# Giving the output-DMA semaphores of the mLSTM head loop an initial count from vector memsets, and shifting every wait on them by one step

A Trainium2 kernel in raw Bass, reviewed for correctness before it was run.

## The reference

~~~python
import jax, jax.numpy as jnp
from jax import lax
import numpy as np
D_MODEL = 1024
BATCH = 1
SEQ = 1024
DEPTH = 1
DEC_BATCH = 8
DEC_SEQ = 8
PAST_LEN = 8192
PAGE_SIZE = 128
D_CONV = D_MODEL
CONV_WIDTH = 31
D_MLSTM = D_MODEL
N_HEADS = 4
HEAD_DIM = D_MLSTM // N_HEADS
CHUNK = 128
D_FF = 2816
N_MOD = 9
N_IN = 2 * D_CONV + 4 * D_MLSTM + 2 * D_MODEL + 2 * N_HEADS
EPS = 1e-6
kernel_name = 'hybrid_conv_mlstm_macaron_step'
def _rmsnorm(x, g):
    xf = x.astype(jnp.float32)
    y = xf * lax.rsqrt(jnp.mean(xf * xf, axis=-1, keepdims=True) + EPS)
    return (y * g.astype(jnp.float32)).astype(x.dtype)
def _layernorm(x, g, b):
    xf = x.astype(jnp.float32)
    mu = jnp.mean(xf, axis=-1, keepdims=True)
    var = jnp.mean(jnp.square(xf - mu), axis=-1, keepdims=True)
    y = (xf - mu) * lax.rsqrt(var + EPS)
    return (y * g.astype(jnp.float32) + b.astype(jnp.float32)).astype(x.dtype)
def _headnorm(h, g):
    y = h * lax.rsqrt(jnp.mean(h * h, axis=-1, keepdims=True) + EPS)
    return y * g.astype(jnp.float32)
def _swiglu(x, w_gate, w_up, w_down):
    return (jax.nn.silu(x @ w_gate) * (x @ w_up)) @ w_down
def _split_cols(p):
    sizes = (D_CONV, D_CONV, D_MLSTM, D_MLSTM, D_MLSTM, D_MLSTM, D_MODEL, D_MODEL, N_HEADS, N_HEADS)
    out, start = [], 0
    for s in sizes:
        out.append(p[..., start:start + s])
        start += s
    return out
def _causal_dwconv(u, buf, w, b):
    full = jnp.concatenate([buf.astype(u.dtype), u], axis=1)
    y = lax.conv_general_dilated(full, w[:, None, :].astype(u.dtype), window_strides=(1,), padding='VALID',
                                 dimension_numbers=('NWC', 'WIO', 'NWC'), feature_group_count=u.shape[-1])
    return y + b, full[:, -(CONV_WIDTH - 1):]
def _mlstm_chunkwise(q, k, v, ig, lf, C0, n0, m0, chunk):
    f32 = jnp.float32
    Bn, T, H, DK = q.shape
    nc = T // chunk
    q = q.astype(f32) * (DK ** -0.5)
    k, v, ig, lf = k.astype(f32), v.astype(f32), ig.astype(f32), lf.astype(f32)
    def to_chunks(a):
        return a.reshape((Bn, nc, chunk) + a.shape[2:]).swapaxes(0, 1)
    causal = jnp.tril(jnp.ones((chunk, chunk), dtype=bool))
    def step(carry, xs):
        C, n, m = carry
        qc, kc, vc, ic, fc = xs
        bcum = jnp.cumsum(fc, axis=1).transpose(0, 2, 1)
        ih = ic.transpose(0, 2, 1)
        dmat = bcum[:, :, :, None] - bcum[:, :, None, :] + ih[:, :, None, :]
        dmat = jnp.where(causal, dmat, -jnp.inf)
        inter = bcum + m[:, :, None]
        m_t = jnp.maximum(inter, jnp.max(dmat, axis=-1))
        w_intra = jnp.exp(dmat - m_t[..., None])
        w_inter = jnp.exp(inter - m_t)
        s = jnp.einsum('blhd,bshd->bhls', qc, kc) * w_intra
        num = jnp.einsum('bhls,bshe->blhe', s, vc) + jnp.einsum('bhl,bhed,blhd->blhe', w_inter, C, qc)
        den = jnp.sum(s, axis=-1) + w_inter * jnp.einsum('bhd,blhd->bhl', n, qc)
        den = jnp.maximum(jnp.abs(den), jnp.exp(-m_t))
        h = num / den.transpose(0, 2, 1)[..., None]
        b_last = bcum[:, :, -1]
        dec = b_last[:, :, None] - bcum + ih
        m_new = jnp.maximum(b_last + m, jnp.max(dec, axis=-1))
        a_prev = jnp.exp(b_last + m - m_new)
        ws = jnp.exp(dec - m_new[..., None])
        C_new = a_prev[..., None, None] * C + jnp.einsum('bhs,bshe,bshd->bhed', ws, vc, kc)
        n_new = a_prev[..., None] * n + jnp.einsum('bhs,bshd->bhd', ws, kc)
        return (C_new, n_new, m_new), h
    init = (C0.astype(f32), n0.astype(f32), m0.astype(f32))
    (C, n, m), hs = lax.scan(step, init, (to_chunks(q), to_chunks(k), to_chunks(v), to_chunks(ig), to_chunks(lf)))
    h = hs.swapaxes(0, 1).reshape(Bn, T, H, v.shape[-1])
    return h, C, n, m
def _layer(x, c, conv_buf, C0, n0, m0, chunk, w_ada, b_ada, norm_ffn1, w1_gate, w1_up, w1_down, norm_mix,
           w_in, b_in, w_dw, b_dw, ln_conv_g, ln_conv_b, w_conv_out, mh_norm, w_mlstm_out, w_out,
           norm_ffn2, w2_gate, w2_up, w2_down):
    Bn, T, _ = x.shape
    mod = jax.nn.silu(c) @ w_ada + b_ada
    sh1, sc1, g1, sh2, sc2, g2, sh3, sc3, g3 = [t[:, None, :] for t in jnp.split(mod, N_MOD, axis=-1)]
    h = _rmsnorm(x, norm_ffn1) * (1 + sc1) + sh1
    x = x + 0.5 * g1 * _swiglu(h, w1_gate, w1_up, w1_down)
    u = _rmsnorm(x, norm_mix) * (1 + sc2) + sh2
    p = u @ w_in + b_in
    ca, cg, q, k, v, o, ga, gb, ip, fp = _split_cols(p)
    glu = ca * jax.nn.sigmoid(cg)
    y, conv_new = _causal_dwconv(glu, conv_buf, w_dw, b_dw)
    a_out = jax.nn.silu(_layernorm(y, ln_conv_g, ln_conv_b)) @ w_conv_out
    heads = lambda t: t.reshape(Bn, T, N_HEADS, HEAD_DIM)
    hm, C, n, m = _mlstm_chunkwise(heads(q), heads(k), heads(v), ip, jax.nn.log_sigmoid(fp), C0, n0, m0, chunk)
    hm = _headnorm(hm, mh_norm).reshape(Bn, T, D_MLSTM).astype(x.dtype)
    b_out = (jax.nn.sigmoid(o) * hm) @ w_mlstm_out
    z = jax.nn.sigmoid(ga) * a_out + jax.nn.sigmoid(gb) * b_out
    x = x + g2 * (z @ w_out)
    h = _rmsnorm(x, norm_ffn2) * (1 + sc3) + sh3
    x = x + 0.5 * g3 * _swiglu(h, w2_gate, w2_up, w2_down)
    return x, conv_new, C, n, m
def setup_inputs(seed: int = 0) -> dict:
    key = jax.random.key(seed)
    keys = list(jax.random.split(key, 40))
    cnt = [0]
    def nrm(shape, scale):
        kk = keys[cnt[0]]
        cnt[0] += 1
        return scale * jax.random.normal(kk, shape, jnp.float32)
    L = DEPTH
    d_in = D_MODEL ** -0.5
    inp = {}
    inp['x_prompt'] = nrm((BATCH, SEQ, D_MODEL), 1.0)
    inp['x_sample'] = nrm((DEC_BATCH, DEC_SEQ, D_MODEL), 1.0)
    inp['c_prompt'] = nrm((BATCH, D_MODEL), 1.0)
    inp['c_sample'] = nrm((DEC_BATCH, D_MODEL), 1.0)
    inp['state_conv'] = nrm((L, DEC_BATCH, CONV_WIDTH - 1, D_CONV), 0.5)
    inp['state_C'] = nrm((L, DEC_BATCH, N_HEADS, HEAD_DIM, HEAD_DIM), 0.5)
    inp['state_n'] = nrm((L, DEC_BATCH, N_HEADS, HEAD_DIM), 0.5)
    inp['state_m'] = nrm((L, DEC_BATCH, N_HEADS), 0.5) + 1.0
    inp['w_ada'] = nrm((L, D_MODEL, N_MOD * D_MODEL), 0.5 * d_in)
    inp['b_ada'] = nrm((L, N_MOD * D_MODEL), 0.02)
    inp['norm_ffn1'] = 1.0 + nrm((L, D_MODEL), 0.02)
    inp['w1_gate'] = nrm((L, D_MODEL, D_FF), d_in)
    inp['w1_up'] = nrm((L, D_MODEL, D_FF), d_in)
    inp['w1_down'] = nrm((L, D_FF, D_MODEL), D_FF ** -0.5)
    inp['norm_mix'] = 1.0 + nrm((L, D_MODEL), 0.02)
    inp['w_in'] = nrm((L, D_MODEL, N_IN), d_in)
    inp['b_in'] = nrm((L, N_IN), 0.02).at[:, -N_HEADS:].add(jnp.linspace(3.0, 6.0, N_HEADS))
    inp['w_dw'] = nrm((L, CONV_WIDTH, D_CONV), CONV_WIDTH ** -0.5)
    inp['b_dw'] = nrm((L, D_CONV), 0.02)
    inp['ln_conv_g'] = 1.0 + nrm((L, D_CONV), 0.02)
    inp['ln_conv_b'] = nrm((L, D_CONV), 0.02)
    inp['w_conv_out'] = nrm((L, D_CONV, D_MODEL), D_CONV ** -0.5)
    inp['mh_norm'] = 1.0 + nrm((L, N_HEADS, HEAD_DIM), 0.02)
    inp['w_mlstm_out'] = nrm((L, D_MLSTM, D_MODEL), D_MLSTM ** -0.5)
    inp['w_out'] = nrm((L, D_MODEL, D_MODEL), d_in)
    inp['norm_ffn2'] = 1.0 + nrm((L, D_MODEL), 0.02)
    inp['w2_gate'] = nrm((L, D_MODEL, D_FF), d_in)
    inp['w2_up'] = nrm((L, D_MODEL, D_FF), d_in)
    inp['w2_down'] = nrm((L, D_FF, D_MODEL), D_FF ** -0.5)
    inp['final_norm'] = 1.0 + nrm((D_MODEL,), 0.02)
    return inp
def reference(x_prompt, x_sample, c_prompt, c_sample, state_conv, state_C, state_n, state_m,
              w_ada, b_ada, norm_ffn1, w1_gate, w1_up, w1_down, norm_mix, w_in, b_in, w_dw, b_dw,
              ln_conv_g, ln_conv_b, w_conv_out, mh_norm, w_mlstm_out, w_out, norm_ffn2, w2_gate, w2_up,
              w2_down, final_norm):
    f32 = jnp.float32
    bp, T = x_prompt.shape[0], x_prompt.shape[1]
    ts = x_sample.shape[1]
    yp, ys = x_prompt, x_sample
    conv_p, C_p, n_p, m_p = [], [], [], []
    conv_s, C_s, n_s, m_s = [], [], [], []
    for l in range(DEPTH):
        wl = (w_ada[l], b_ada[l], norm_ffn1[l], w1_gate[l], w1_up[l], w1_down[l], norm_mix[l], w_in[l], b_in[l],
              w_dw[l], b_dw[l], ln_conv_g[l], ln_conv_b[l], w_conv_out[l], mh_norm[l], w_mlstm_out[l], w_out[l],
              norm_ffn2[l], w2_gate[l], w2_up[l], w2_down[l])
        yp, cv, C, n, m = _layer(yp, c_prompt,
                                 jnp.zeros((bp, CONV_WIDTH - 1, D_CONV), x_prompt.dtype),
                                 jnp.zeros((bp, N_HEADS, HEAD_DIM, HEAD_DIM), f32),
                                 jnp.zeros((bp, N_HEADS, HEAD_DIM), f32),
                                 jnp.zeros((bp, N_HEADS), f32),
                                 min(CHUNK, T), *wl)
        conv_p.append(cv.astype(state_conv.dtype))
        C_p.append(C.astype(state_C.dtype))
        n_p.append(n.astype(state_n.dtype))
        m_p.append(m.astype(state_m.dtype))
        ys, cv, C, n, m = _layer(ys, c_sample, state_conv[l], state_C[l], state_n[l], state_m[l], ts, *wl)
        conv_s.append(cv.astype(state_conv.dtype))
        C_s.append(C.astype(state_C.dtype))
        n_s.append(n.astype(state_n.dtype))
        m_s.append(m.astype(state_m.dtype))
    y_prompt = _rmsnorm(yp, final_norm)
    y_sample = _rmsnorm(ys, final_norm)
    return (y_prompt, y_sample, jnp.stack(conv_p), jnp.stack(C_p), jnp.stack(n_p), jnp.stack(m_p),
            jnp.stack(conv_s), jnp.stack(C_s), jnp.stack(n_s), jnp.stack(m_s))
_drawn_inputs = setup_inputs
def setup_inputs(seed=0):
    import zlib
    import numpy as np
    out = dict(_drawn_inputs(seed))
    spreads = {}
    factors = {'norm_ffn1': 8.0,
     'b_dw': 8.0,
     'ln_conv_g': 200.0,
     'ln_conv_b': 200.0,
     'mh_norm': 200.0,
     'norm_ffn2': 22.686,
     'final_norm': 23.946}
    for name, (base, spread) in spreads.items():
        noise = np.random.default_rng([zlib.crc32(name.encode()), seed]).standard_normal(out[name].shape)
        drawn = base * np.exp(spread * noise) if base else spread * noise
        out[name] = __import__('jax').numpy.asarray(drawn.astype(out[name].dtype))
    for name, factor in factors.items():
        out[name] = (out[name] * factor).astype(out[name].dtype)
    return out
~~~

## The kernel before

This version passed the check below.

Parts that the change does not touch are left out, as marked.

~~~python
from contextlib import ExitStack, contextmanager
import numpy as np
import concourse.bass as bass
from concourse import mybir
from concourse.alu_op_type import AluOpType as ALU
ACT = mybir.ActivationFunctionType
F32 = mybir.dt.float32
F32R = mybir.dt.float32r
P = 128
D = 1024
KT = D // P
NP = 1024
NB, TB = 8, 8
NT = NP + NB * TB
GW = 364
GROUPS = [(0, GW), (GW, 2 * GW), (2 * GW, NT)]
W = 3 * GW
LP = NP - 2 * GW
FF = 2816
FT = FF // P
FG = FT // 2
NV = 9
CW = 31
PAST = CW - 1
H = 4
HD = D // H
CH = 128
NC = NP // CH
C1 = HD + 1
NMOD = 9
EPS = 1e-6
MASKED = -1e30
AB = 4
JOBS_FFN = 2 * FT + 8 * FG
JOBS_BEFORE_TAIL = 1 + JOBS_FFN + 1 + 1 + 8 * KT
MEANS_AFTER = (1, 4)
N_UNITS = 2 * (2 * FT + 2 * FG) + 8 * KT + 3 * KT
class Tally:
    def __init__(self):
        self.n, self.turn, self.per = 0, None, 0
    def __call__(self, more=0):
        n = self.n + more
        return n if self.turn is None else self.turn * self.per + n
    def add(self, k=1):
        self.n += k
        return self()
@contextmanager
def repeat(eng, times, *tallies):
    start = [t.n for t, _ in tallies]
    with eng.Fori(0, times) as turn:
        for t, per in tallies:
            t.turn, t.per = turn, per
        yield turn
        for (t, per), n in zip(tallies, start):
            assert t.n - n == per, (t.n - n, per)
    for (t, per), n in zip(tallies, start):
        t.turn, t.n = None, n + per * times
class Jobs:
    def __init__(self):
        self.job, self.unit, self.part = Tally(), Tally(), Tally()
    def slot(self):
        return self.job.n % 2
    def used(self, more=0):
        t = self.job
        n = (t.n + more) // 2
        return n if t.turn is None else t.turn * (t.per // 2) + n
    def _take(self, tally):
        tally.add()
# ... lines 69 to 73 left out
    def take_part(self):
        return self._take(self.part)
    def per(self, jobs, units, parts):
        return (self.job, jobs), (self.unit, units), (self.part, parts)
def trunk(nc, t_in, t_out):
    with ExitStack() as ctx:
# ... lines 80 to 89 left out
        TILE = W * 4
# ... lines 91 to 108 left out
        ada = place("ada", [P, AB, D], F32, r_s)
        b_cur = place("b_cur", [P, 2, W], F32, r_s)
        th = place("th", [P, 2, W], F32, r_s + 2 * TILE)
        r_z = at[0]
        glu = own("glu", [P, 2, PAST + NP])
        glus = own("glus", [P, 2, NB, PAST + TB])
        st = own("st", [P, 3, 2, C1])
        c_cur = own("c_cur", [P, 2, C1])
        ktok = own("ktok", [P, HD])
        vaug = own("vaug", [P, C1])
# ... lines 119 to 165 left out
        slots = ctx.enter_context(nc.psum_tensor("slots", [P, 2, 3, 512], F32))
        bank_x = ctx.enter_context(nc.psum_tensor("bank_x", [P, 512], F32))
        bank_y = ctx.enter_context(nc.psum_tensor("bank_y", [P, 512], F32))
        x_keep = nc.dram_tensor("x_keep", (P, KT, W), F32, kind="Internal").ap()
        b_keep = nc.dram_tensor("b_keep", (H, P, 2, W), F32, kind="Internal").ap()
        ga_keep = nc.dram_tensor("ga_keep", (KT, P, W), F32, kind="Internal").ap()
        gb_keep = nc.dram_tensor("gb_keep", (KT, P, W), F32, kind="Internal").ap()
        def sem(name):
            return ctx.enter_context(nc.semaphore(name))
# ... lines 175 to 189 left out
        head_ready, d_ready, rd_ready, r_ready, hs_ready = (sem(n) for n in ("head_ready", "d_ready", "rd_ready", "r_ready", "hs_ready"))
        st_in, st_out = [sem(f"st_in{i}") for i in range(3)], [sem(f"st_out{i}") for i in range(3)]
        c_out, m_out, b_out = sem("c_out"), sem("m_out"), sem("b_out")
        m_ready = sem("m_ready")
        th_out = [sem("th_out0"), sem("th_out1")]
        taps_done, glus_in, conv_out = sem("taps_done"), sem("glus_in"), [sem("conv_out0"), sem("conv_out1")]
        b_back = [sem("b_back0"), sem("b_back1")]
# ... lines 197 to 216 left out
        PIECES = pieces()
# ... lines 218 to 225 left out
        def _(sp):
            unit, batch = Tally(), Tally()
            def load_unit():
                slot = unit.n % 2
                if unit.n >= 2:
                    sp.wait_ge(w_split, unit(-1))
                n = unit()
                src = t_in["w_units"][n] if unit.turn is None else t_in["w_units"][bass.ds(n, 1)].rearrange("o p n -> p (o n)")
                sp.dma_start(w_raw[:, slot, :], src).then_inc(w_in[slot], 16)
                unit.add()
            def load_ada():
                for j in range(AB):
                    if batch.n >= 1:
                        sp.wait_ge(ada_used, (batch() - 1) * AB + j + 1)
                    n = batch() * AB + j
                    src = t_in["ada_units"][n] if batch.turn is None else t_in["ada_units"][bass.ds(n, 1)].rearrange("o p n -> p (o n)")
                    sp.dma_start(ada[:, j, :], src).then_inc(ada_in[j], 16)
                batch.add()
# ... lines 244 to 273 left out
                sp.dma_start(glus[:, t, :, 0:PAST], t_in["state_conv"][t]).then_inc(glus_in, 16)
            sp.wait_ge(wg_cleared, 1)
            sp.dma_start(wg_raw[:, :, 0:4], t_in["w_if"][:, :, 0:4]).then_inc(gate_w_in, 16)
            sp.dma_start(wg_raw[:, :, 32:36], t_in["w_if"][:, :, 4:8]).then_inc(gate_w_in, 16)
            for _ in range(2):
                load_unit()
            with repeat(sp, H - 1, (unit, 16)):
                for _ in range(16):
                    load_unit()
            for _ in range(12):
                load_unit()
            tail = Jobs()
            tail.job.n = JOBS_BEFORE_TAIL
            reads = []
            for m in range(KT):
                reads.append(tail.take_unit()[::2])
                if m in MEANS_AFTER:
                    tail.take_part()
            def load_gate(n):
                src = (gb_keep if n < KT else ga_keep)[n % KT]
                if n >= 2:
                    if n - 2 < KT:
                        sp.wait_ge(slot_free[reads[n - 2][0]], reads[n - 2][1])
                    else:
                        sp.wait_ge(z_done, n - 1 - KT)
                sp.dma_start(th[:, n % 2, :], src).then_inc(g_back[n % 2], 16)
            load_unit()
            load_unit()
            sp.wait_ge(b_out, 16 * H)
            for k in range(KT):
                if k >= 2:
                    sp.wait_ge(b_ready, k - 1)
                sp.dma_start(b_cur[:, k % 2, :], b_keep[k // 2, :, k % 2, :]).then_inc(b_back[k % 2], 16)
            for s in range(2):
                sp.wait_ge(th_out[s], 16 * KT)
            load_gate(0)
            load_gate(1)
            for n in range(2 * KT):
                load_unit()
                if n + 2 < 2 * KT:
                    load_gate(n + 2)
            sp.wait_ge(unit_done, unit.n - 2)
            for k in range(KT):
                sp.dma_start(x[:, k, :], x_keep[:, k, :]).then_inc(x_back[k], 16)
            for _ in range(KT - 2):
                load_unit()
            for _ in range(4):
                load_unit()
            with repeat(sp, FG - 1, (unit, 6)):
                for _ in range(6):
                    load_unit()
            load_unit()
            load_unit()
            assert unit.n == N_UNITS, (unit.n, N_UNITS)
            for k in range(KT):
                sp.wait_ge(out_ready, k + 1)
                sp.dma_start(t_out["y"][k], work[:, 4 + k % 4, 0:NT]).then_inc(out_done[k % 4], 16)
            for n in range(4):
                sp.wait_ge(out_done[n], 16 * KT // 4)
            for t in range(2):
                sp.wait_ge(conv_out[t], 16 * KT)
            sp.wait_ge(m_out, 16)
        @block.gpsimd
        def _(pool):
            unit = Tally()
            pool.memset(ident[:], 0.0).then_inc(tables, 1)
            pool.memset(mask[:], 0.0).then_inc(tables, 1)
# ... lines 341 to 346 left out
            def split(slot, first):
                pool.wait_ge(w_in[slot], (unit() - slot) * 8 + 16)
                if not first:
                    pool.wait_ge(unit_done, unit(-1))
                pool.tensor_tensor(w_hi[:, slot, :], w_raw[:, slot, :], one[:].to_broadcast([P, D]), ALU.mult).then_inc(w_hi_done, 1)
# ... lines 352 to 361 left out
        def _(pe):
            jobs, batch = Jobs(), Tally()
            hid = Tally()
            xu, yu = Tally(), Tally()
            steps, heads = Tally(), Tally()
            sts = [Tally() for _ in range(3)]
            def open_slot():
                s = jobs.slot()
# ... lines 370 to 378 left out
            def project(hi, lo, ready=None, base=0, between=None):
# ... lines 380 to 382 left out
                for k in range(KT):
                    if ready is not None:
                        pe.wait_ge(ready, base + k + 1)
                    last = three_passes(s, lambda w: w[:, u, k * P:(k + 1) * P], hi, lo, k, KT)
# ... lines 387 to 407 left out
            def modulate(bank):
                if batch.turn is not None or batch.n >= 2:
                    same = 1 if batch.turn is None and bank != "last" else 0
                    pe.wait_ge(ada_free, batch(-same))
                b = bank_y if bank == "y" else bank_x
# ... lines 413 to 426 left out
            def ffn(p, ada_too):
# ... lines 428 to 432 left out
                extra = [(batch, 1)] if ada_too else []
                with repeat(pe, FG - 1, *jobs.per(12, 6, 6), (hid, 2), *extra):
                    project(u_hi, u_lo)
                    project(u_hi, u_lo)
# ... lines 437 to 483 left out
            def piece(kind, i, stage):
                if i < 0:
                    return
                a, L = seg(kind, i)
                mem = c_cur if kind == "p" else st[:, i % 3]
                pe.wait_ge(x_free, xu())
                if stage == 0:
# ... lines 491 to 501 left out
                elif stage == 1:
                    if kind == "s":
                        pe.wait_ge(st_in[i % 3], 16 * sts[i % 3](1))
                        sts[i % 3].add()
                    if kind == "s":
                        pe.wait_ge(y_free, yu())
# ... lines 508 to 532 left out
            def section_b(n_units):
                s = jobs.slot()
                for more in (0, 1):
                    pe.wait_ge(slot_free[(s + more) % 2], jobs.used(more))
                pe.wait_ge(head_ready, heads.add())
                pe.wait_ge(x_free, xu())
                pe.matmul(bank_x[:, 0:NC + NB], ones[:], apm[:], start=True, stop=True).then_inc(x_full, 1)
# ... lines 540 to 544 left out
                            piece(*PIECES[(n * KT + k) * each + i])
                    project(u_hi, u_lo, between=between)
                piece("s", NB - 1, 3)
            sx = [(sts[0], 3), (sts[1], 3), (sts[2], 2)]
            with repeat(pe, H - 1, *jobs.per(16, 16, 0), (xu, 65), (yu, 48), (steps, 16), (heads, 1), *sx):
                section_a()
                section_b(8)
            section_a()
            section_b(4)
            for m in range(KT):
                project(u_hi, u_lo, b_ready if m == 0 else None)
                if m == MEANS_AFTER[0]:
                    reduce_features(a_tmp[:, 5], y_cent, 1)
                if m == MEANS_AFTER[1]:
                    reduce_features(b_cur[:, 0], ysq_added, KT)
            for m in range(KT):
                project(a_hi, a_lo, a_ready if m == 0 else None)
            for m in range(KT):
                project(u_hi, u_lo, z_ready if m == 0 else None)
            reduce_features(ss, sq_added, 3 * KT)
            ffn(2, False)
            reduce_features(ss, sq_added, 4 * KT)
        @block.scalar
        def _(act):
            jobs = Jobs()
            sqs = Tally()
            xu, yu = Tally(), Tally()
            steps = Tally()
            outs = [Tally(), Tally()]
            taps = Tally()
            sts, stores = [Tally() for _ in range(3)], [Tally() for _ in range(3)]
            heads = Tally()
            def squares(p):
                for k in range(KT):
                    if p > 0:
                        act.wait_ge(x_final, (p - 1) * KT + k + 1)
                    elif k == 0:
                        act.wait_ge(x_in, 32)
                    if sqs.n >= 2:
                        act.wait_ge(sq_added, sqs(-1))
                    act.activation(sq[k % 2][:, 0:NT], x[:, k, 0:NT], ACT.Square).then_inc(sq_done, 1)
                    sqs.add()
            def root(dst):
                s, done, _ = jobs.take_part()
                act.wait_ge(part_done, done)
                act.activation(tile3(dst), bank3(s), ACT.Sqrt, bias=eps[:, 0:1]).then_inc(slot_free[s], 1)
            def norm(p):
                squares(p)
                root(rstd)
                sh = mods[:, 3 * p * KT:(3 * p + 1) * KT, :]
                for k in range(KT):
                    act.wait_ge(t_ready, p * KT + k + 1)
                    act.activation(u_hi[:, k, 0:NP], tn[k % 2][:, 0:NP], ACT.Identity, bias=sh[:, k, 0:1])
                    act.activation(u_hi[:, k, NP:NT], tn[k % 2][:, NP:NT], ACT.Copy).then_inc(hi_ready, 1)
            def ffn():
                def gate():
                    s, done, _ = jobs.take_unit()
                    act.wait_ge(unit_done, done)
                    act.activation(tile3(sg), bank3(s), ACT.Silu).then_inc(slot_free[s], 1)
                def high(j, up):
                    act.wait_ge(slot_free[up[0]], up[2])
                    act.activation(hid_hi[:, j, :], prod, ACT.Copy).then_inc(hid_hi_done, 1)
                for j in range(2):
                    gate()
                    high(j, jobs.take_unit())
                with repeat(act, FG - 1, *jobs.per(12, 6, 6)):
                    gate()
                    up = jobs.take_unit()
# ... lines 613 to 656 left out
            def conv_gate(h1, t):
                if outs[t].turn is not None:
                    act.wait_ge(th_out[t], 16 * outs[t]())
                gate_tile(th[:, t, :], bias_of(h1, 8 + 2 * t))
            def conv_stores(h1, t):
                s, _, freed = jobs.take_unit()
                act.wait_ge(slot_free[s], freed)
                act.dma_start(at_tile(t_out["conv_p"], 2 * h1 + t, "o p n -> p (o n)"),
                              glu[:, t, NP:NP + PAST]).then_inc(conv_out[t], 16)
                act.dma_start(at_tile(t_out["conv_s"], 2 * h1 + t, "o p b n -> p (o b) n"),
                              glus[:, t, :, TB:TB + PAST]).then_inc(conv_out[t], 16)
            act.wait_ge(biases_ready, 1)
            for t in range(2):
                conv_gate(0, t)
                conv_stores(0, t)
            def section_a(h):
                for j in range(8):
                    if j >= 6:
                        gate_tile(qkvo[:, j, :], bias_of(h, j))
                        continue
                    s, done, _ = jobs.take_unit()
                    act.wait_ge(unit_done, done)
                    act.activation(tile3(qkvo[:, j, :]), bank3(s), ACT.Identity, bias=bias_of(h, j),
                                   scale=HD ** -0.5 if j < 2 else 1.0).then_inc(slot_free[s], 1)
            def st_dram(t, h, b):
                return t[h, b] if isinstance(h, int) else t[bass.ds(h, 1), b].rearrange("o p m c -> p (o m) c")
            def load_state(h, b):
                n = b % 3
                if stores[n].turn is not None or stores[n].n:
                    act.wait_ge(st_out[n], 16 * stores[n]())
                act.dma_start(st[:, n], st_dram(t_in["state"], h, b)).then_inc(st_in[n], 16)
            def piece(h, kind, i, stage):
                if i < 0:
                    return
                _, L = seg(kind, i)
                c = col_h[:, i, :] if kind == "p" else cols_h[:, i, :]
                if stage == 0:
                    act.wait_ge(x_full, xu.add())
                    act.activation(ktok[0:L, :], bank_x[0:L, 0:HD], ACT.Copy)
                    act.activation(vaug[0:L, 0:HD], bank_x[0:L, HD:2 * HD], ACT.Copy)
                    act.activation(vws[0:L, 0:HD], bank_x[0:L, HD:2 * HD], ACT.Copy, scale=c[0:L, 3:4]).then_inc(x_free, 1)
                    act.wait_ge(y_full, yu.add())
                    act.activation(dw[0:L, 0:L], bank_y[0:L, P:P + L], ACT.Exp, bias=c[0:L, 0:1]).then_inc(d_ready, 1)
                elif stage == 1:
                    act.wait_ge(x_full, xu.add())
                    act.activation(tin[0:L, :], bank_x[0:L, 0:C1], ACT.Copy, scale=c[0:L, 1:2]).then_inc(x_free, 1)
                    yu.add()
                elif stage == 2:
                    act.wait_ge(rd_ready, steps.add())
                    act.activation(tin[0:L, 0:HD], hn[0:L, 0:HD], ACT.Square, scale=small[0:L, 0:1],
                                   accum_out=small[0:L, 1:2])
                    act.drain()
                    act.activation(small[0:L, 2:3], small[0:L, 1:2], ACT.Sqrt, bias=eps[0:L, 0:1],
                                   scale=1.0 / HD).then_inc(r_ready, 1)
                    xu.add()
                    yu.add()
                    if kind == "s":
                        act.wait_ge(y_free, yu())
                        act.dma_start(st_dram(t_out["C_s"], h, i), st[:, i % 3]).then_inc(st_out[i % 3], 16)
                        stores[i % 3].add()
                        if i + 2 < NB:
                            load_state(h, i + 2)
                else:
                    xu.add()
            def section_b(h, n_units, last):
                if not last:
                    act.wait_ge(taps_done, taps.add())
                    for t in range(2):
                        act.dma_start(glus[:, t, :, 0:PAST],
                                      t_in["state_conv"][bass.ds(2 * h + 2 + t, 1)].rearrange("o p b n -> p (o b) n")
                                      ).then_inc(glus_in, 16)
                load_state(h, 0)
                load_state(h, 1)
                xu.add()
                each = len(PIECES) // (KT * n_units)
                for n in range(n_units):
                    for q in PIECES[n * KT * each:(n + 1) * KT * each]:
                        piece(h, *q)
                    if n_units == 8 and n < 4:
                        (conv_stores if n % 2 else conv_gate)(h + 1, n // 2)
                        continue
                    j = n - (n_units - 4)
                    t = j % 2
                    if outs[t].turn is not None or outs[t].n:
                        act.wait_ge(th_out[t], 16 * outs[t]())
                    gate_tile(th[:, t, :], bias_of(h, 12 + j))
                    dst = at_tile(ga_keep if j < 2 else gb_keep, 2 * h + t, "o p n -> p (o n)")
                    act.drain()
                    act.dma_start(dst, th[:, t, :]).then_inc(th_out[t], 16)
                    outs[t].add()
                piece(h, "s", NB - 1, 3)
                act.wait_ge(x_free, xu())
                act.dma_start(at_tile(b_keep, h, "o p m n -> p (o m) n"), b_cur[:]).then_inc(b_out, 16)
                act.dma_start(at_tile(t_out["C_p"], h, "o p m n -> p (o m) n"), c_cur[:]).then_inc(c_out, 16)
            sx = [(stores[0], 3), (stores[1], 3), (stores[2], 2), (outs[0], 2), (outs[1], 2), (taps, 1)]
            xu.add(2)
            yu.add(2)
            act.wait_ge(x_out, 16)
            with repeat(act, H - 1, *jobs.per(16, 16, 0), (xu, 65), (yu, 48), (steps, 16), *sx) as h:
                section_a(h)
                section_b(h, 8, False)
            section_a(H - 1)
            section_b(H - 1, 4, True)
            for k in range(KT):
                act.wait_ge(b_back[k % 2], 16 * (k // 2 + 1))
                act.activation(u_hi[:, k, :], b_cur[:, k % 2, :], ACT.Copy).then_inc(b_hi_done, 1)
            for k in range(KT):
                act.wait_ge(y_cent, k + 2)
                if k >= 2:
                    act.wait_ge(ysq_added, k - 1)
                act.activation(a_tmp[:, 6 + k % 2, 0:NT], y[:, k, 0:NT], ACT.Square).then_inc(ysq_done, 1)
            for _ in range(2):
                jobs.take_unit()
            jobs.take_part()
            for _ in range(3):
                jobs.take_unit()
            root(b_cur[:, 0, :])
            for k in range(KT):
                act.wait_ge(y_norm, k + 1)
                act.activation(y[:, k, :], y[:, k, :], ACT.Silu, bias=vecs[:, LN_B, k:k + 1],
                               scale=vecs[:, LN_G, k:k + 1])
                act.drain()
                act.activation(a_hi[:, k, :], y[:, k, :], ACT.Copy).then_inc(a_hi_done, 1)
            for _ in range(3):
                jobs.take_unit()
            for k in range(KT):
                jobs.take_unit()
                act.wait_ge(z_done, k + 1)
                act.activation(u_hi[:, k, :], z[:, k, :], ACT.Copy).then_inc(z_hi_done, 1)
            for _ in range(KT):
                jobs.take_unit()
            norm(2)
            ffn()
            squares(3)
            root(rstd)
            for n in range(3):
                act.wait_ge(st_out[n], 16 * stores[n].n)
            act.wait_ge(c_out, 16 * H)
        @block.vector
        def _(dve):
            jobs = Jobs()
            batch, prods, sqs = Tally(), Tally(), Tally()
            xu, yu, steps, heads = Tally(), Tally(), Tally(), Tally()
            def stt(out, in0, scalar, in1, op0, op1):
                return dve.scalar_tensor_tensor(out=out, in0=in0, scalar=scalar, in1=in1, op0=op0, op1=op1)
            def ada_evac(bank):
                batch.add()
                dve.wait_ge(ada_used, batch() * AB)
                b = (bank_x if bank == "x" else bank_y)[:, 0:16 * AB].rearrange("p (j n) -> p j n", j=AB)[:, :, 0:NV]
                if batch.turn is None:
                    n = (batch.n - 1) * AB
                    dst, bias = mods[:, n:n + AB, :], b_ada[:, n:n + AB]
                else:
                    n = batch(-1) * AB
                    dst, bias = mods[:, bass.ds(n, AB), :], b_ada[:, bass.ds(n, AB)]
                dve.tensor_tensor(dst, b, bias.unsqueeze(2).to_broadcast([P, AB, NV]), ALU.add).then_inc(ada_free, 1)
            def derive_norm(p, gain):
                stt(m_a[:, p], mods[:, (3 * p + 1) * KT:(3 * p + 2) * KT, :], 1.0,
                    vecs[:, gain, :].unsqueeze(2).to_broadcast([P, KT, NV]), ALU.add, ALU.mult)
            def derive_gate(p):
                dve.tensor_scalar(m_g[:, p], mods[:, (3 * p + 2) * KT:(3 * p + 3) * KT, :], 0.5, None, ALU.mult)
            def sum_squares(p):
                for k in range(KT):
                    dve.drain()
                    dve.wait_ge(sq_done, sqs.add())
                    if k == 0:
# ... lines 823 to 856 left out
            def residual(s, p, m, final=None):
# ... lines 858 to 864 left out
                last = dve.tensor_tensor(x[:, m, NP:NT], x[:, m, NP:NT], xs_tmp[:], ALU.add)
                if final is not None:
                    last.then_inc(final, 1)
            def ffn(p, ada_too):
# ... lines 869 to 898 left out
                extra = [(batch, 1)] if ada_too else []
                with repeat(dve, FG - 1, *jobs.per(12, 6, 6), (prods, 2), *extra):
                    product()
                    down()
# ... lines 903 to 980 left out
            def conv_gate(t):
                s, _, freed = jobs.take_unit()
                dve.drain()
                dve.wait_ge(slot_free[s], freed)
                dve.tensor_scalar(th[:, t, :], th[:, t, :], 0.5, 0.5, ALU.mult, ALU.add)
            def conv_value(h1, t):
                dve.drain()
                s, done, _ = jobs.take_unit()
                dve.wait_ge(unit_done, done)
                if convs[t].turn is not None:
                    dve.wait_ge(conv_out[t], 16 * convs[t]())
                convs[t].add(2)
                b = bias_of(h1, 9 + 2 * t)
                stt(glu[:, t, PAST:PAST + 2 * GW].rearrange("p (g n) -> p g n", g=2), slots[:, s, 0:2, 0:GW], b,
                    th[:, t, 0:2 * GW].rearrange("p (g n) -> p g n", g=2), ALU.add, ALU.mult)
                stt(glu[:, t, PAST + 2 * GW:PAST + NP], slots[:, s, 2, 0:LP], b, th[:, t, 2 * GW:NP], ALU.add, ALU.mult)
                stt(glus[:, t, :, PAST:PAST + TB], sample3(slots[:, s, 2, LP:LP + NB * TB]), b,
                    sample3(th[:, t, NP:NT]), ALU.add, ALU.mult).then_inc(slot_free[s], 1)
            convs = [Tally(), Tally()]
            dve.memset(glu[:, :, 0:PAST], 0.0)
            conv_gate(0)
            conv_value(0, 0)
            conv_gate(1)
            conv_value(0, 1)
            for n in range(4):
                bank, full, free, use = ((bank_x, x_full, x_free, xu), (bank_y, y_full, y_free, yu))[n % 2]
                dve.wait_ge(full, use.add())
                L = P if n < 2 else TB
                dst = (col if n < 2 else cols)[:, 4 * (n % 2):4 * (n % 2) + 4, :]
                src = bank[0:L].rearrange("p (c q e) -> p c q e", c=4, q=4)[:, :, :, 0:4]
                dve.tensor_copy(dst.rearrange("p c (q h) -> p c q h", q=4), src).then_inc(free, 1)
            dve.memset(y[:, :, NT:W], 0.0)
            dve.memset(vaug[:, HD:C1], 1.0)
            dve.memset(b_cur[:, :, NT:W], 0.0)
            dve.drain()
            def prelude(h):
                of_head = (lambda t, n: t[:, :, h:16:4]) if isinstance(h, int) else (
                    lambda t, n: t.rearrange("p c (q h) -> p c q h", q=4)[:, :, :, bass.ds(h, 1)].rearrange("p c q h -> p c (q h)"))
                sel = ident[0:4, h:h + 1] if isinstance(h, int) else ident[0:4, bass.ds(h, 1)]
                dve.drain()
                dve.wait_ge(c_out, 16 * heads())
                dve.wait_ge(b_out, 16 * heads())
                dve.tensor_copy(col_h[:], of_head(col[:], NC))
                dve.tensor_copy(cols_h[:], of_head(cols[:], NB))
                dve.tensor_scalar(g_cur[:], g_row[:], sel, -1.0, ALU.mult, ALU.mult)
                dve.tensor_scalar(apm[:], apv[:], sel, None, ALU.mult)
                dve.memset(c_cur[:], 0.0).then_inc(head_ready, 1)
                heads.add()
            def taps(h):
                tiles = [2 * h, 2 * h + 1]
                pick = lambda t: (y[:, tiles[t], :] if isinstance(h, int) else y[:, bass.ds(tiles[t], 1), :].rearrange("p a n -> p (a n)"))
                if isinstance(h, int):
                    dve.tensor_copy(dw_cur[:], w_dw[:, 2 * h:2 * h + 2, :])
                else:
                    dve.tensor_copy(dw_cur[:], w_dw[:, bass.ds(2 * h, 2), :])
                for j in range(CW):
                    dve.drain()
                    if j == 0:
                        dve.wait_ge(glus_in, 32 * heads())
                    for t in range(2):
                        yt = pick(t)
                        w = dw_cur[:, t, j:j + 1]
                        for out, src in ((yt[:, 0:NP], glu[:, t, j:j + NP]),
                                         (sample3(yt[:, NP:NT]), glus[:, t, :, j:j + TB])):
                            if j == 0:
                                b = vecs[:, B_DW, 2 * h + t:2 * h + t + 1] if isinstance(h, int) else vecs[:, B_DW, bass.ds(2 * h + t, 1)]
                                last = dve.tensor_scalar(out, src, w, b, ALU.mult, ALU.add)
                            else:
                                last = stt(out, src, w, out, ALU.mult, ALU.add)
                last.then_inc(taps_done, 1)
# ... lines 1051 to 1059 left out
            def piece(h, kind, i, stage):
# ... lines 1061 to 1063 left out
                c = col_h[:, i, :] if kind == "p" else cols_h[:, i, :]
                mem = c_cur if kind == "p" else st[:, i % 3]
                if stage == 0:
                    xu.add()
# ... lines 1068 to 1092 left out
                else:
                    dve.wait_ge(x_full, xu.add())
                    for m in range(2):
                        g = vecs[:, MH, 2 * h + m:2 * h + m + 1] if isinstance(h, int) else vecs[:, MH, bass.ds(2 * h + m, 1)]
                        last = stt(b_cur[:, m, a:a + L], bank_x[:, m * P:m * P + L], g, qkvo[:, 6 + m, a:a + L], ALU.mult, ALU.mult)
                    last.then_inc(x_free, 1)
                    dve.drain()
            def section_b(h, n_units):
# ... lines 1101 to 1104 left out
                each = len(PIECES) // (KT * n_units)
                for n in range(n_units):
                    for q in PIECES[n * KT * each:(n + 1) * KT * each]:
                        piece(h, *q)
                    if n_units == 8 and n < 4:
                        if n % 2 == 0:
                            conv_gate(n // 2)
                        else:
                            conv_value(h + 1, n // 2)
                    else:
                        jobs.take_unit()
                piece(h, "s", NB - 1, 3)
            with repeat(dve, H - 1, *jobs.per(16, 16, 0), (xu, 65), (yu, 48), (steps, 16), (heads, 1), (convs[0], 2), (convs[1], 2)) as h:
                section_a(h)
                section_b(h, 8)
            section_a(H - 1)
            section_b(H - 1, 4)
            for k in range(KT):
                dve.wait_ge(b_hi_done, k + 1)
                dve.tensor_tensor(u_lo[:, k, :], b_cur[:, k % 2, :], u_hi[:, k, :].bitcast(F32), ALU.subtract).then_inc(b_ready, 1)
            ysum, yss = a_tmp[:, 5], b_cur[:, 0]
            dve.drain()
            for k in range(1, KT):
                last = dve.tensor_tensor(ysum, y[:, 0, :] if k == 1 else ysum, y[:, k, :], ALU.add)
                if k == KT - 1:
                    last.then_inc(y_cent, 1)
                dve.drain()
            for n in range(3):
                dve.wait_ge(st_out[n], 16 * [12, 12, 8][n])
            dve.wait_ge(c_out, 16 * H)
            for t in range(2):
                dve.wait_ge(conv_out[t], 16 * KT)
            def gated(n):
                m = n % KT
                s, done, _ = jobs.take_unit()
                dve.wait_ge(unit_done, done)
                dve.wait_ge(g_back[n % 2], 16 * (n // 2 + 1))
                if n < KT:
                    stt(tile3(z[:, m, :]), tile3(th[:, n % 2, :]), 1.0, bank3(s), ALU.add, ALU.mult).then_inc(slot_free[s], 1)
                else:
                    dve.drain()
                    stt(tile3(th[:, n % 2, :]), tile3(th[:, n % 2, :]), 1.0, bank3(s), ALU.add, ALU.mult).then_inc(slot_free[s], 1)
                    dve.drain()
                    dve.tensor_tensor(z[:, m, :], z[:, m, :], th[:, n % 2, :], ALU.add).then_inc(z_done, 1)
            gated(0)
            gated(1)
            s, done, _ = jobs.take_part()
            dve.wait_ge(part_done, done)
            dve.tensor_copy(tile3(ysum), bank3(s)).then_inc(slot_free[s], 1)
            dve.drain()
            for k in range(KT):
                dve.tensor_tensor(y[:, k, :], y[:, k, :], ysum, ALU.subtract).then_inc(y_cent, 1)
                if k:
                    dve.drain()
                    dve.wait_ge(ysq_done, k)
                    if k == 1:
                        dve.tensor_copy(yss[:, 0:NT], a_tmp[:, 6, 0:NT]).then_inc(ysq_added, 1)
                    else:
# ... lines 1163 to 1226 left out
def kernel(**inputs):
# ... lines 1228 to 1257 left out
    }
    outs = {"y": (KT, P, NT), "conv_p": (KT, P, PAST), "conv_s": (KT, P, NB, PAST), "m": (H, 1 + NB),
            "C_p": (H, P, 2, C1), "C_s": (H, NB, P, 2, C1)}
    nc = bacc.Bacc("TRN2", target_bir_lowering=False, num_devices=1, dynamic_dma_scratch_size=64)
    arrays = {n: np.ascontiguousarray(v) for n, v in feats.items()}
    t_in = {n: nc.dram_tensor(n + "_dram", v.shape, F32, kind="ExternalInput").ap() for n, v in arrays.items()}
    t_out = {n: nc.dram_tensor(n + "_out", s, F32, kind="ExternalOutput").ap() for n, s in outs.items()}
    trunk(nc, t_in, t_out)
    res = run_bass_kernel_spmd(nc, [{n + "_dram": v for n, v in arrays.items()}], core_ids=[0]).results[0]
    r = {n: np.asarray(res[n + "_out"]) for n in outs}
    y = r["y"].reshape(D, NT).T
    c_p = r["C_p"].transpose(0, 2, 1, 3).reshape(1, 1, H, HD, C1)
# ... lines 1270 to 1277 left out
~~~

## The change

The head loop guards buffer reuse with waits on `b_out`, `c_out`, `st_out` and `th_out`, and on the first trip the first wait for each buffer asked for a count of zero. The change lets the vector engine's set-up memsets of `b_cur`, `c_cur`, `st` and the padding of `th` carry one increment of 16 each, so that "buffer is free" is a real event from the start. `Tally` takes a starting value, the scalar engine's `outs` and `stores` start at one, and all thresholds rise by 16. The special cases for a first use in `load_state` and in the scalar engine's `section_b`, and tallies no longer needed, are removed.

~~~diff
--- before.py
+++ after.py
@@ -35,10 +35,10 @@
 JOBS_BEFORE_TAIL = 1 + JOBS_FFN + 1 + 1 + 8 * KT
 MEANS_AFTER = (1, 4)
 N_UNITS = 2 * (2 * FT + 2 * FG) + 8 * KT + 3 * KT
 class Tally:
-    def __init__(self):
-        self.n, self.turn, self.per = 0, None, 0
+    def __init__(self, n=0):
+        self.n, self.turn, self.per = n, None, 0
     def __call__(self, more=0):
         n = self.n + more
         return n if self.turn is None else self.turn * self.per + n
     def add(self, k=1):
@@ -298,15 +298,15 @@
                         sp.wait_ge(z_done, n - 1 - KT)
                 sp.dma_start(th[:, n % 2, :], src).then_inc(g_back[n % 2], 16)
             load_unit()
             load_unit()
-            sp.wait_ge(b_out, 16 * H)
+            sp.wait_ge(b_out, 16 * (H + 1))
             for k in range(KT):
                 if k >= 2:
                     sp.wait_ge(b_ready, k - 1)
                 sp.dma_start(b_cur[:, k % 2, :], b_keep[k // 2, :, k % 2, :]).then_inc(b_back[k % 2], 16)
             for s in range(2):
-                sp.wait_ge(th_out[s], 16 * KT)
+                sp.wait_ge(th_out[s], 16 * (KT + 1))
             load_gate(0)
             load_gate(1)
             for n in range(2 * KT):
                 load_unit()
@@ -569,12 +569,11 @@
             jobs = Jobs()
             sqs = Tally()
             xu, yu = Tally(), Tally()
             steps = Tally()
-            outs = [Tally(), Tally()]
+            outs = [Tally(1), Tally(1)]
             taps = Tally()
-            sts, stores = [Tally() for _ in range(3)], [Tally() for _ in range(3)]
-            heads = Tally()
+            stores = [Tally(1) for _ in range(3)]
             def squares(p):
                 for k in range(KT):
                     if p > 0:
                         act.wait_ge(x_final, (p - 1) * KT + k + 1)
@@ -681,10 +680,9 @@
             def st_dram(t, h, b):
                 return t[h, b] if isinstance(h, int) else t[bass.ds(h, 1), b].rearrange("o p m c -> p (o m) c")
             def load_state(h, b):
                 n = b % 3
-                if stores[n].turn is not None or stores[n].n:
-                    act.wait_ge(st_out[n], 16 * stores[n]())
+                act.wait_ge(st_out[n], 16 * stores[n]())
                 act.dma_start(st[:, n], st_dram(t_in["state"], h, b)).then_inc(st_in[n], 16)
             def piece(h, kind, i, stage):
                 if i < 0:
                     return
@@ -736,10 +734,9 @@
                         (conv_stores if n % 2 else conv_gate)(h + 1, n // 2)
                         continue
                     j = n - (n_units - 4)
                     t = j % 2
-                    if outs[t].turn is not None or outs[t].n:
-                        act.wait_ge(th_out[t], 16 * outs[t]())
+                    act.wait_ge(th_out[t], 16 * outs[t]())
                     gate_tile(th[:, t, :], bias_of(h, 12 + j))
                     dst = at_tile(ga_keep if j < 2 else gb_keep, 2 * h + t, "o p n -> p (o n)")
                     act.drain()
                     act.dma_start(dst, th[:, t, :]).then_inc(th_out[t], 16)
@@ -790,9 +787,9 @@
             squares(3)
             root(rstd)
             for n in range(3):
                 act.wait_ge(st_out[n], 16 * stores[n].n)
-            act.wait_ge(c_out, 16 * H)
+            act.wait_ge(c_out, 16 * (H + 1))
         @block.vector
         def _(dve):
             jobs = Jobs()
             batch, prods, sqs = Tally(), Tally(), Tally()
@@ -1010,17 +1007,22 @@
                 src = bank[0:L].rearrange("p (c q e) -> p c q e", c=4, q=4)[:, :, :, 0:4]
                 dve.tensor_copy(dst.rearrange("p c (q h) -> p c q h", q=4), src).then_inc(free, 1)
             dve.memset(y[:, :, NT:W], 0.0)
             dve.memset(vaug[:, HD:C1], 1.0)
-            dve.memset(b_cur[:, :, NT:W], 0.0)
+            dve.memset(b_cur[:, :, NT:W], 0.0).then_inc(b_out, 16)
+            dve.memset(c_cur[:], 0.0).then_inc(c_out, 16)
+            for n in range(3):
+                dve.memset(st[:, n], 0.0).then_inc(st_out[n], 16)
+            for t in range(2):
+                dve.memset(th[:, t, NT:W], 0.0).then_inc(th_out[t], 16)
             dve.drain()
             def prelude(h):
                 of_head = (lambda t, n: t[:, :, h:16:4]) if isinstance(h, int) else (
                     lambda t, n: t.rearrange("p c (q h) -> p c q h", q=4)[:, :, :, bass.ds(h, 1)].rearrange("p c q h -> p c (q h)"))
                 sel = ident[0:4, h:h + 1] if isinstance(h, int) else ident[0:4, bass.ds(h, 1)]
                 dve.drain()
-                dve.wait_ge(c_out, 16 * heads())
-                dve.wait_ge(b_out, 16 * heads())
+                dve.wait_ge(c_out, 16 * heads(1))
+                dve.wait_ge(b_out, 16 * heads(1))
                 dve.tensor_copy(col_h[:], of_head(col[:], NC))
                 dve.tensor_copy(cols_h[:], of_head(cols[:], NB))
                 dve.tensor_scalar(g_cur[:], g_row[:], sel, -1.0, ALU.mult, ALU.mult)
                 dve.tensor_scalar(apm[:], apv[:], sel, None, ALU.mult)
@@ -1129,10 +1131,10 @@
                 if k == KT - 1:
                     last.then_inc(y_cent, 1)
                 dve.drain()
             for n in range(3):
-                dve.wait_ge(st_out[n], 16 * [12, 12, 8][n])
-            dve.wait_ge(c_out, 16 * H)
+                dve.wait_ge(st_out[n], 16 * [13, 13, 9][n])
+            dve.wait_ge(c_out, 16 * (H + 1))
             for t in range(2):
                 dve.wait_ge(conv_out[t], 16 * KT)
             def gated(n):
                 m = n % KT
~~~

## The check

The check is the build for the chip, then a run in the instruction-level simulator with its race detector on. The run must end, and the outputs must be finite and agree with the reference within bounds. The ways it can end:

A. it passes
B. a data race: two accesses to the same memory (SBUF, PSUM or DRAM) that nothing orders, a PSUM bank conflict among them
C. a semaphore race: a wait that different increments can meet, or an increment or clear that is not ordered with a wait and can change what the wait sees
D. deadlock or hang: instructions wait on each other for ever, whether the build finds the cycle, the simulator stops, or the run times out
E. NaN or inf turns up in an output or on the way
F. wrong values: finite, but they differ from the reference by more than the check allows
G. a read of memory that was never written or still holds another tile's data, or an access out of bounds
H. the build refuses the kernel: no space, an operand or instruction that the hardware rules do not allow, or a check of the builder such as low-precision accumulation
I. the chip stops the program with an error

## The review, before the run

The risk is in the counts, then in whether the early memsets touch memory that another engine still uses, then in mixing vector and DMA increments on one semaphore.

**`c_out`, `b_out`.** Each gets 16 from a memset and 16 from each of four head DMAs, 80 in all.
- `prelude` waits for `16 * heads(1)` before `heads.add()`. That is 16, 32, 48 in the loop and 64 for the last head: the memset plus every earlier head's store.
- SP waits for `16 * (H + 1)` on `b_out`. ACT and DVE wait for the same on `c_out`. Both are 80.
- No DMA can stand in for the memset at the first wait. Head 0's stores follow `head_ready`, which DVE gives only after that wait.

**`st_out`.**
- Stores per head are 3, 3, 2, so the totals with the memset are 13, 13, 9. These match `[13, 13, 9]` and `stores[n].n` at the end (1 + 9 + 3, 1 + 9 + 3, 1 + 6 + 2).
- At head h, the first `load_state` of buffer 0 waits for 16·(3h + 1): the memset and all earlier stores.
- `load_state(h, 3)` runs after store 0 and waits for 16·(3h + 2).
- Each store follows a load that waited for the previous one, so one store per buffer is in flight.

**`th_out`.**
- Two stores per head per half give 8, plus the memset is 9, which is `KT + 1`.
- The pre-loop `conv_gate(0, t)` has `turn` None and does not wait, which avoids a deadlock with the later memset.
- In the loop the first `conv_gate` waits for 16. That orders ACT's rewrite of `th[:, t, :]` after the padding memset.

**`Tally(1)` in `repeat`.** The assert compares differences, so the start value cancels. `turn * per + n` gives 1, 3, 5 for `outs` and 1, 4, 7 for `stores[0]`. After the loop `t.n = n + per * times` gives 7 and 10. The removed conditions were always true where they stood, since every call is in the loop or follows earlier stores.

**Memory order of the memsets.**
- `th` padding: ACT's first gate writes reach DVE through `slot_free`. DVE has already rewritten all of `th[:, t, :]`, and a drain in `conv_value` lies between.
- `c_cur`: the next writer is DVE's own memset in `prelude`, after drains. PE sees it after `head_ready`.
- `st`: this is a new early write. It lies between `glus` and `c_cur` in the layout, and `glu` and `vaug` nearby are already written by DVE here. The memsets follow the waits on all four `x_full`/`y_full` transposes, so PE has finished its earlier reads. The load DMA into `st` waits for the memset's increment.
- The `z` overlay still waits for all stores, at the raised thresholds.

**Deadlock.** The memsets precede the vector loop and need nothing from ACT's loop. ACT's new nonzero first waits are therefore always met.

**Values.** Every initialised byte is overwritten before use, or was zeroed anyway. No arithmetic changes.

**Build.** The removed `sts` and `heads` have no use in the scalar code shown. A use in its omitted lines would raise a name error, which seems unlikely.

**Least trusted place.** `.then_inc(st_out[n], 16)` and its siblings put a 16-step increment from a compute instruction on a semaphore that DMAs also use. The Trainium skill's DMA page advises a dedicated semaphore that is zero at first DMA use. The value here is still a multiple of 16, and each memset increment is ordered before the first DMA increment by a wait or by the head chain, so a race report has no basis. A builder rule on the step size cannot be excluded. Second is an unseen overlay on `st`.

Chances: A 0.75, B 0.06, C 0.06, D 0.03, E 0.01, F 0.02, G 0.01, H 0.05, I 0.01.

Forecast: A

## The result

The version passed the check.

## Which parts matter

Each of these was run through the same check:

- the change without its part at lines 302 to 308 (from `sp.wait_ge(b_out, 16 * H)`) of the kernel before: failed with a data race ("RaceCondition: Single-core race (core 0) / WRITE(b_cur_62) without proper synchronization with prior op WRITE(b_cur_62) which is DVE instruction #1849, but this WRITE is only synchronized with DVE instructions through #1840. The current op is SDMA packets on HWDGE queue of SP (qSPDynamicHW) engines 0,1,2,3,4,5,6,7,8,9,10,11,12,13,14,15 (#219 on engine 0). / Prior Instruction I-11461 : DVE TensorScalarPtr wait:S[x_full]>=229 out=[dt.float32@b_cur_62_set+384:[[2184, 128], [1, 128]]] in=[dt.float32@bank_x_set:[[512, 128], [1, 128]], dt.float32@vecs_88_set+6")
- the change without its part at lines 794 to 1014 (from `act.wait_ge(c_out, 16 * H)`) of the kernel before: deadlocked ("DeadlockException: Deadlock detected! / simulate(): machine quiescent with 6 timeline(s) still parked — deadlock: /   core 0 I-10202: parked on SemWait { wait: SyncWait { sync_type: semaphore, id: 160, ant_name: Some("c_out"), wait_mode: sem_ge_reg, wait_value: None, wait_reg: Some("DVE_tmp_10199") }, receive_overhead_ns: 11 }")
- the change without its part at lines 1021 to 1134 (from `dve.wait_ge(c_out, 16 * heads())`) of the kernel before: failed with a data race ("RaceCondition: Single-core race (core 0) / WRITE(c_cur_67) without proper synchronization with prior op READ(c_cur_67) that updates c_out to 32, but this WRITE only waited on c_out >= 0. The prior op is SDMA packets on HWDGE queue of Activation (qActDynamicHW) engines 0,1,2,3,4,5,6,7,8,9,10,11,12,13,14,15 (#32 on engine 0). / Prior Instruction I-9163 : ACT DMACopy out=[dt.float32@C_p_out_set:R[Activation_tmp_9161][[514, 128], [1, 514]], R64[Activation_bcreg1_lo:Activation_bcreg1_hi]] in=[dt.float32@c_cur_67_set:[[514, 128], [1, 514]], R64[Activation_bcre")

## Why

The change adds one increment of 16 to `b_out`, `c_out`, each `st_out[n]` and each `th_out[t]`. Every threshold on those semaphores must then rise by 16. It holds because increments and thresholds were changed together, and the three runs with a part left out show what happens when they are not.

**`b_out`.** The memset gives 16 and the four head stores bring it to 32, 48, 64 and 80. SP waits with `sp.wait_ge(b_out, 16 * (H + 1))`, which is 80, before it loads `b_cur` for the tail.

With the old `16 * H`, the wait at 64 is met by the memset and three stores, while the last head still uses `b_cur`. That run failed with a data race on `b_cur_62` between SP's DMA and a DVE instruction that reads `bank_x` and `vecs`. This matches the last stage of `piece`, `stt(b_cur[:, m, a:a + L], bank_x[...], g, ...)`. The part left out also held SP's `th_out` wait, and no report tests that wait separately.

**The first wait of `prelude`.** It is now `dve.wait_ge(c_out, 16 * heads(1))`, which asks for 16 at head 0. It stands before `dve.memset(c_cur[:], 0.0).then_inc(head_ready, 1)`. PE's `section_b` waits for `head_ready`, and ACT's store with `.then_inc(c_out, 16)` stands at the end of its own `section_b`, after a wait on `x_free`.

So a head store cannot meet the first wait, and only the memset `dve.memset(c_cur[:], 0.0).then_inc(c_out, 16)` can. It stands earlier in the same DVE program. The run without lines 794 to 1014 lost these memset increments. The parked wait shown is on `c_out`, with a wait value held in a DVE register, which fits `prelude` inside the loop. Six timelines were parked and the other five are not shown. The part also held the memset increments that ACT's first waits on `st_out` and `th_out` need, so those waits were not isolated.

**The later waits of `prelude`.** `16 * heads(1)` gives 16, 32, 48 and 64, that is, the memset plus all earlier heads' stores. With the old `heads()`, the wait at head 1 is 16, which the memset alone meets. Head 0's store raises `c_out` to 32 and may still be reading `c_cur` when `prelude` clears it.

That run reported a write of `c_cur` against ACT's store out of `c_cur`. The writing instruction is not in the printed text, and the clear in `prelude` fits it. The text says the write "only waited on c_out >= 0", where the count from the code for head 1 is 16. The difference is not explained by what is shown, but neither value reaches 32. That part also held the `b_out` wait of `prelude`, the `st_out` numbers and DVE's late `c_out` wait, which were not isolated.

**`st_out` and `th_out`.** These rest on counting and on the pass. Stores are 3, 3, 2 per head, so 12, 12, 8 over four heads, and 13, 13, 9 with the memset. `th_out` has two stores per head and half, so 8, and 9 with the memset, which is `KT + 1`.

`Tally(1)` makes ACT's waits start at 16. `repeat` checks only the difference, so the start value does not upset its assert. Leaving out the `Tally(1)` starts alone was not run.

**The early memsets.** The padding of `th` is cleared after DVE has rewritten `th[:, t, :]`, with drains between. `st` is cleared before ACT's load, which waits for that memset's increment. The race detector accepted both. The layout of what shares bytes with `st` is partly left out.

**Mixed increments.** The build and the simulator accepted a step of 16 from a vector memset on semaphores that DMAs also raise. The wait at 16 orders the memset before the first DMA on `st_out`. On `c_out` and `b_out` the `head_ready` chain does so.

## On a chip

The Trainium skill's overview gives compute semaphores a step of 1, and its page "DMA: Bandwidth & Descriptors" asks for a dedicated DMA semaphore that is 0 at first DMA use. Here a vector memset adds 16 before the first DMA increment, so the simulator pass leaves open whether the chip treats this the same. No chip run is shown.

## The review in hindsight

The forecast of A was right. The deciding step was the count of `c_out` and `b_out` against every waiter, together with the remark that head 0's stores follow `head_ready`, "which DVE gives only after that wait". The run without the memset increments deadlocked with a DVE wait on `c_out` parked, which fits that dependence. The two runs with old thresholds raced on `b_cur` and `c_cur`, the buffers whose counts the review had worked out.

The review named the step of 16 from a compute instruction as its least trusted place. The build and the simulator raised no objection to it. The point remains open only for a chip. The counts for `st_out` and `th_out` are correct on paper, though no run isolates them. No real flaw shows.

## What to carry to other kernels

When a semaphore gets an extra initial increment, list every wait on it in every engine and raise each threshold by the same amount. A wait left at the old value is met one event early, which here gave races on `b_cur` and `c_cur`. Raised thresholds without the new increment can wait for a store that itself lies behind the wait, which here gave a deadlock. Count the totals over all trips, final drains included.
